# A change to a kernel

A Trainium2 kernel in Tile. Each change is traced through the code before it is run; then its result is given, and at the end why.

## The inputs

From the reference program:

~~~python
D_MODEL = 1024
BATCH = 1
SEQ = 256
DEPTH = 2
HEAD_DIM = 64
BLOCK_Q = 128
A_HEADS = 8
A_KV_HEADS = 2
A_WINDOW = 128
B_HEADS = 8
B_KV_HEADS = 2
CMP_LEN = 32
CMP_STRIDE = 16
CMP_HIDDEN = 256
SLC_BLOCK = 64
SLC_TOPN = 8
B_WINDOW = 256
N_ATT_HEADS = A_HEADS + B_HEADS
A_Q_W = A_HEADS * HEAD_DIM
A_KV_W = A_KV_HEADS * HEAD_DIM
B_Q_W = B_HEADS * HEAD_DIM
B_KV_W = B_KV_HEADS * HEAD_DIM
N_GATES = 3 * B_HEADS
IN_SPLITS = (A_Q_W, A_KV_W, A_KV_W, B_Q_W, B_KV_W, B_KV_W, B_KV_W, B_KV_W, B_KV_W, B_KV_W, N_GATES)
IN_PROJ_W = sum(IN_SPLITS)
ATT_W = N_ATT_HEADS * HEAD_DIM
GMLP_W = D_MODEL
GMLP_GROUPS = 8
GMLP_CHUNK = 128
D_FF = 2816
N_EXPERTS = 8
TOP_K = 2
D_FF_EXPERT = 3584
MOE_BLOCK = 256
DN_ALPHA = (2.0 * DEPTH) ** 0.25
DN_BETA = (8.0 * DEPTH) ** -0.25
LN_EPS = 1e-5
N_EVEN = (DEPTH + 1) // 2
N_ODD = DEPTH // 2
kernel_name = 'hybrid_swa_nsa_gmlp_moe_deepnorm'
~~~

The reference program's inputs, by name, type and shape:

~~~text
x: float32 [1, 256, 1024]
att_w_in: float32 [1, 1024, 2072]
att_sinks: float32 [1, 8]
cmp_pe_k: float32 [1, 32, 64]
cmp_wk1: float32 [1, 2048, 256]
cmp_wk2: float32 [1, 256, 64]
cmp_pe_v: float32 [1, 32, 64]
cmp_wv1: float32 [1, 2048, 256]
cmp_wv2: float32 [1, 256, 64]
att_w_o: float32 [1, 1024, 1024]
ffn_w_gate: float32 [1, 1024, 2816]
ffn_w_up: float32 [1, 1024, 2816]
ffn_w_down: float32 [1, 2816, 1024]
gmlp_w_in: float32 [1, 1024, 2048]
gmlp_ln_g: float32 [1, 1024]
gmlp_ln_b: float32 [1, 1024]
gmlp_w_s: float32 [1, 8, 128, 128]
gmlp_b_s: float32 [1, 8, 128]
gmlp_w_out: float32 [1, 1024, 1024]
moe_w_router: float32 [1, 1024, 8]
moe_w_gate: float32 [1, 8, 1024, 3584]
moe_w_up: float32 [1, 8, 1024, 3584]
moe_w_down: float32 [1, 8, 3584, 1024]
ln_g: float32 [2, 2, 1024]
ln_b: float32 [2, 2, 1024]
~~~

## The kernel

This version passes the check below.

~~~python
import math
from contextlib import ExitStack
import concourse.bass as bass
import concourse.tile as tile
from concourse import mybir
from concourse._compat import with_exitstack
from concourse.masks import make_identity
F32 = mybir.dt.float32
F32R = mybir.dt.float32r
BF16 = mybir.dt.bfloat16
I32 = mybir.dt.int32
AF = mybir.ActivationFunctionType
OP = mybir.AluOpType
AX = mybir.AxisListType
P = 128
T = 256
NB = T // P
D = 1024
KD = D // P
HD = 64
HEADS = 8
N_CMP = 15
FF = 2816
NE = 8
FE = 3584
ALPHA = 4.0 ** 0.25
EPS = 1e-5
NEG = -1.0e30
SLOPES = [2.0 ** (-8.0 * (i + 1) / 16.0) for i in range(16)]
W_BUFS, W_BUFS_LATE, WS_BUFS = 4, 7, 3
def bcast_rows(row, n):
    return bass.AP(tensor=row.tensor, offset=row.offset, ap=[[0, P], [1, n]])
@with_exitstack
def tile_hybrid_gmlp_moe(
    ctx, tc, x, att_w_in, att_sinks, cmp_pe_k, cmp_wk1, cmp_wk2, cmp_pe_v, cmp_wv1, cmp_wv2, att_w_o,
    ffn_w_gate, ffn_w_up, ffn_w_down, gmlp_w_in, gmlp_ln_g, gmlp_ln_b, gmlp_w_s, gmlp_b_s, gmlp_w_out,
    moe_w_router, moe_w_gate, moe_w_up, moe_w_down, ln_g, ln_b, out, taps=None,
):
    nc = tc.nc
    V, S, G, PE = nc.vector, nc.scalar, nc.gpsimd, nc.tensor
    def tap(name, ap):
        if taps and name in taps:
            nc.sync.dma_start(taps[name], ap)
    const = ctx.enter_context(tc.tile_pool(name="const", bufs=1))
    res = ctx.enter_context(tc.tile_pool(name="res", bufs=1))
    stream = ctx.enter_context(tc.tile_pool(name="stream", bufs=1))
    layers = ctx.enter_context(ExitStack())
    trunk = layers.enter_context(tc.tile_pool(name="trunk", bufs=1, side="right", reuse_waits="tile"))
    psum = ctx.enter_context(tc.tile_pool(name="psum", bufs=1, space=bass.MemoryType.PSUM))
    def ps_a():
        return psum.tile([P, 512], F32, name="ps_a", tag="a", bufs=4)
    def ps_d():
        return psum.tile([P, 512], F32, name="ps_d", tag="d", bufs=2)
    def ps_t():
        return psum.tile([P, 512], F32, name="ps_t", tag="t", bufs=2)
    rings = {"w": [0, [(stream, W_BUFS)]], "s": [0, [(stream, WS_BUFS)]]}
    def slot(name):
        ring = rings[name]
        at = ring[0] % sum(n for _, n in ring[1])
        ring[0] += 1
        for pool, n in ring[1]:
            if at < n:
                return pool, n
            at -= n
    def load_w(src, a, b):
        pool, n = slot("w")
        w = pool.tile([P, a, b], F32, name="w", tag="w", bufs=n)
        nc.sync.dma_start(w, src)
        return w
    def split_w(w, a, b, lo_engine=None):
        pool, n = slot("s")
        wh = pool.tile([P, a, b], F32R, name="wh", tag="wh", bufs=n)
        wl = pool.tile([P, a, b], F32R, name="wl", tag="wl", bufs=n)
        S.copy(wh, w)
        (lo_engine or V).tensor_tensor(wl, w, wh.bitcast(F32), op=OP.subtract)
        return wh, wl
    def weights(src, a, b, lo_engine=None):
        return split_w(load_w(src, a, b), a, b, lo_engine)
    def split_into(hi, lo, src):
        S.copy(hi, src)
        V.tensor_tensor(lo, src, hi.bitcast(F32), op=OP.subtract)
    x_nat = res.tile([P, NB, D], F32, name="x_nat", tag="x", bufs=1)
    for b in range(NB):
        nc.sync.dma_start(x_nat[:, b, :], x[0, b * P:(b + 1) * P, :])
    ident = const.tile([P, P], F32)
    make_identity(nc, ident)
    neg_half = const.tile([P, 1], F32)
    V.memset(neg_half, -0.5)
    def new_T():
        hi = trunk.tile([P, KD, T], F32R, name="xth", tag="xth", bufs=1)
        lo = trunk.tile([P, KD, T], F32R, name="xtl", tag="xtl", bufs=1)
        return hi, lo
    def transpose_block(hi, lo, nat, b):
        for g in range(KD // 4):
            pt = ps_t()
            for i in range(4):
                k = 4 * g + i
                PE.transpose(pt[:, i * P:(i + 1) * P], nat[:, b, k * P:(k + 1) * P], ident)
            split_into(hi[:, 4 * g:4 * g + 4, b * P:(b + 1) * P], lo[:, 4 * g:4 * g + 4, b * P:(b + 1) * P],
                       pt.rearrange("p (k t) -> p k t", t=P))
    def ln_params(g_row, b_row, pool, tag="ln_gb"):
        gb = pool.tile([P, 2, D], F32, name="ln_gb", tag=tag, bufs=1)
        G.dma_start(gb[:, 0, :], bcast_rows(g_row, D))
        G.dma_start(gb[:, 1, :], bcast_rows(b_row, D))
        return gb
    def layer_norm(dst, src, gb):
        st = res.tile([P, 2, 6], F32, name="ln_st", tag="ln_st", bufs=2)
        mv = res.tile([P, 2], F32, name="ln_mv", tag="ln_mv", bufs=2)
        rs = res.tile([P, 1], F32, name="ln_rs", tag="ln_rs", bufs=2)
        for j in range(2):
            V.bn_stats(st[:, j, :], src[:, j * 512:(j + 1) * 512])
        V.bn_aggr(mv, st)
        V.tensor_scalar(mv[:, 1:2], mv[:, 1:2], EPS, None, op0=OP.add)
        G.tensor_tensor(rs, mv[:, 1:2], neg_half, op=OP.pow)
        V.scalar_tensor_tensor(dst, src, mv[:, 0:1], gb[:, 0, :], op0=OP.subtract, op1=OP.mult)
        V.scalar_tensor_tensor(dst, dst, rs, gb[:, 1, :], op0=OP.mult, op1=OP.add)
    def residual(z, nat, accs, b):
        for h in range(2):
            sl = slice(h * 512, (h + 1) * 512)
            V.scalar_tensor_tensor(z[:, b, sl], nat[:, b, sl], ALPHA, accs[b][h], op0=OP.mult, op1=OP.add)
    def mm_rows(accs, lhs_h, lhs_l, parts, first, last):
        n = sum(len(ks) for _, _, ks in parts)
        for b in range(NB):
            ts = slice(b * P, (b + 1) * P)
            at = 0
            for wh, wl, ks in parts:
                for i, k in enumerate(ks):
                    at += 1
                    for half, acc in enumerate(accs[b]):
                        hs = slice(half * 512, (half + 1) * 512)
                        PE.matmul(acc, lhs_h[:, k, ts], wh[:, i, hs], start=first and at == 1, stop=False)
                        PE.matmul(acc, lhs_l[:, k, ts], wh[:, i, hs], start=False, stop=False)
                        PE.matmul(acc, lhs_h[:, k, ts], wl[:, i, hs], start=False, stop=last and at == n)
    def rows_2k(w, g):
        return weights(w[g * 256:(g + 1) * 256, :].rearrange("(k p) c -> p k c", p=P), 2, D)
    def square_rows(accs, lhs_h, lhs_l, w, order):
        for n, grp in enumerate(order):
            parts = [(*rows_2k(w, g), (2 * g, 2 * g + 1)) for g in grp]
            mm_rows(accs, lhs_h, lhs_l, parts, n == 0, n == len(order) - 1)
    def mm_cols(acc, lhs_h, lhs_l, w, js):
        wh, wl = w
        for k in range(KD):
            PE.matmul(acc, wh[:, k, js], lhs_h[:, k, :], start=k == 0, stop=False)
            PE.matmul(acc, wh[:, k, js], lhs_l[:, k, :], start=False, stop=False)
            PE.matmul(acc, wl[:, k, js], lhs_h[:, k, :], start=False, stop=k == KD - 1)
    xth, xtl = new_T()
    for b in range(NB):
        transpose_block(xth, xtl, x_nat, b)
    with ExitStack() as actx:
        att = actx.enter_context(tc.tile_pool(name="att", bufs=1, side="right", reuse_waits="tile"))
        o_t = att.tile([P, 2 * HEADS // 2, T], F32, name="o_t")
        w_in = att_w_in[0]
        dist = att.tile([P, T], F32, name="dist")
        G.iota(dist, pattern=[[-1, T]], base=P, channel_multiplier=1, allow_small_or_imprecise_dtypes=True)
        neg_a = att.tile([P, T], F32, name="neg_a")
        neg_b = att.tile([P, T], F32, name="neg_b")
        V.tensor_scalar(neg_b, dist, 0.0, NEG, op0=OP.is_lt, op1=OP.mult)
        V.tensor_scalar(neg_a, dist, float(P), NEG, op0=OP.is_ge, op1=OP.mult)
        V.tensor_tensor(neg_a, neg_a, neg_b, op=OP.add)
        dist_c = att.tile([P, NB, 16], F32, name="dist_c")
        G.iota(dist_c, pattern=[[P, NB], [-16, 16]], base=-31, channel_multiplier=1,
               allow_small_or_imprecise_dtypes=True)
        neg_c = att.tile([P, NB, 16], F32, name="neg_c")
        V.tensor_scalar(neg_c, dist_c, 0.0, NEG, op0=OP.is_lt, op1=OP.mult)
        bias_c = att.tile([P, NB, HEADS, 16], F32, name="bias_c")
        for h in range(HEADS):
            V.scalar_tensor_tensor(bias_c[:, :, h, :], dist_c, -SLOPES[HEADS + h], neg_c, op0=OP.mult, op1=OP.add)
        bias = att.tile([P, 2 * HEADS, T], F32, name="bias", tag="bias", bufs=1)
        for h in range(HEADS):
            V.scalar_tensor_tensor(bias[:, h, :], dist, -SLOPES[h], neg_a, op0=OP.mult, op1=OP.add)
        for h in range(HEADS, 2 * HEADS):
            G.tensor_scalar(bias[:, h, :], dist, -SLOPES[h], None, op0=OP.mult)
            G.tensor_tensor(bias[:, h, :], bias[:, h, :], neg_b, op=OP.add)
        sel = att.tile([HD, 32], F32, name="sel")
        V.tensor_tensor(sel, ident[0:HD, 0:32], ident[0:HD, 32:64], op=OP.add)
        q_s = att.tile([P, HEADS, T], F32R, name="q_sa"), att.tile([P, HEADS, T], F32R, name="q_sb")
        k_d = {n: att.tile([P, 2, 2, T], F32R, name=f"k_{n}") for n in "aws"}
        v_s = {n: att.tile([P, NB, 2, P], F32R, name=f"v_{n}") for n in "aws"}
        def proj(w, j):
            acc = ps_a()
            mm_cols(acc[:, :T], xth, xtl, w, slice(j * P, (j + 1) * P))
            return acc[:, :T]
        def w_slab(c0, lo_engine=G):
            return weights(w_in[:, c0:c0 + 256].rearrange("(k p) c -> p k c", p=P), KD, 256, lo_engine)
        def put_q(dst, acc, hp):
            for r in range(2):
                own, other = slice(r * HD, r * HD + HD), slice((1 - r) * HD, (2 - r) * HD)
                h = 2 * hp + r
                S.mul(dst[own, h, :], acc[own, :], HD ** -0.5)
                V.scalar_tensor_tensor(dst[other, h, :], acc[own, :], HD ** -0.5, dst[own, h, :].bitcast(F32),
                                       op0=OP.mult, op1=OP.subtract)
        def put_k(dst, acc):
            for kv in range(2):
                own, other = slice(kv * HD, kv * HD + HD), slice((1 - kv) * HD, (2 - kv) * HD)
                hi = dst[own, kv, 0, :]
                S.copy(hi, acc[own, :])
                S.copy(dst[other, kv, 0, :], acc[own, :])
                V.tensor_tensor(dst[own, kv, 1, :], acc[own, :], hi.bitcast(F32), op=OP.subtract)
                V.tensor_tensor(dst[other, kv, 1, :], acc[own, :], hi.bitcast(F32), op=OP.subtract)
        def put_v(dst, acc):
            vt = att.tile([P, T], F32, name="vt", tag="vt", bufs=2)
            S.copy(vt, acc)
            pt = ps_t()
            for kb in range(NB):
                PE.transpose(pt[:, kb * P:(kb + 1) * P], vt[:, kb * P:(kb + 1) * P], ident)
            pv = pt[:, :T].rearrange("p (b h d) -> p b h d", b=NB, h=2)
            split_into(dst[:, :, :, 0:HD], dst[:, :, :, HD:P], pv)
        def dense_group(q, kd, vs, bias_h, kv, qb, acc, first, last, sink, gate4):
            nk = P * (qb + 1)
            c0 = T - nk
            s_sb = att.tile([P, 4, T], F32, name="s_sb", tag="s_sb", bufs=2)
            st = att.tile([P, 4, 4], F32, name="st", tag="st", bufs=3)
            for pr in range(2):
                sp = ps_a()
                for i in range(2):
                    h4 = 2 * pr + i
                    o = sp[:, i * T:(i + 1) * T]
                    lq = q[:, 4 * kv + h4, qb * P:(qb + 1) * P]
                    PE.matmul(o, lq, kd[:, kv, 0, :], start=True, stop=False)
                    PE.matmul(o, lq, kd[:, kv, 1, :], start=False, stop=True)
                for i in range(2):
                    h4 = 2 * pr + i
                    V.tensor_tensor_reduce(out=s_sb[:, h4, :nk], in0=sp[:, i * T:i * T + nk],
                                           in1=bias[:, bias_h + 4 * kv + h4, c0:T], scale=1.0, scalar=-3.0e38,
                                           op0=OP.add, op1=OP.max, accum_out=st[:, 0, h4:h4 + 1])
            m, den, f, es = st[:, 0, :], st[:, 1, :], st[:, 2, :], st[:, 3, :]
            if sink is not None:
                V.tensor_tensor(m, m, sink, op=OP.max)
                V.tensor_tensor(es, sink, m, op=OP.subtract)
                S.activation(es, es, AF.Exp)
            V.tensor_scalar(m, m, -1.0, None, op0=OP.mult)
            for h4 in range(4):
                S.activation(s_sb[:, h4, :nk], s_sb[:, h4, :nk], AF.Exp, bias=m[:, h4:h4 + 1],
                             accum_out=den[:, h4:h4 + 1])
            if sink is not None:
                V.tensor_tensor(den, den, es, op=OP.add)
            V.reciprocal(f, den)
            if gate4 is not None:
                V.tensor_tensor(f, f, gate4, op=OP.mult)
            for h4 in range(4):
                V.tensor_scalar(s_sb[:, h4, :nk], s_sb[:, h4, :nk], f[:, h4:h4 + 1], None, op0=OP.mult)
            for kb in range(qb + 1):
                pt = ps_t()
                for h4 in range(4):
                    PE.transpose(pt[:, h4 * P:(h4 + 1) * P], s_sb[:, h4, kb * P:(kb + 1) * P], ident)
                ph = att.tile([P, 512], F32R, name="ph", tag="ph", bufs=2)
                pl = att.tile([P, 512], F32R, name="pl", tag="pl", bufs=2)
                split_into(ph, pl, pt)
                PE.matmul(acc, vs[:, kb, kv, :], ph, start=first and kb == 0, stop=False)
                PE.matmul(acc, vs[:, kb, kv, :], pl, start=False, stop=last and kb == qb)
        def put_o(acc, h0, qb):
            tmp = att.tile([HD, 512], F32, name="o_tmp", tag="o_tmp", bufs=1)
            S.copy(tmp, acc[HD:P, :])
            for r in range(2):
                pick = lambda t: t.rearrange("p (c r q) -> p c r q", r=2, q=P)[:, :, r, :]
                V.tensor_tensor(o_t[r * HD:(r + 1) * HD, h0 // 2:h0 // 2 + 2, qb * P:(qb + 1) * P],
                                pick(acc[0:HD, :]), pick(tmp), op=OP.add)
        w = w_slab(1792, V)
        sinks = att.tile([P, HEADS], F32, name="sinks")
        nc.sync.dma_start(sinks, bcast_rows(att_sinks[0], HEADS))
        w_gates = att.tile([P, KD, 24], F32, name="w_gates")
        nc.sync.dma_start(w_gates, w_in[:, 2048:2072].rearrange("(k p) c -> p k c", p=P))
        pe_nat = att.tile([16, 2, P], F32, name="pe_nat")
        w2 = att.tile([P, 2, 2, HD], F32, name="w2")
        for i, (pe, wc) in enumerate(((cmp_pe_k, cmp_wk2), (cmp_pe_v, cmp_wv2))):
            nc.sync.dma_start(pe_nat[:, i, :], pe[0].rearrange("(l r) d -> l (r d)", r=2))
            nc.sync.dma_start(w2[:, i, :, :], wc[0].rearrange("(j p) d -> p j d", p=P))
        put_k(k_d["w"], proj(w, 0))
        put_v(v_s["w"], proj(w, 1))
        def attend_a(kv):
            for qb in range(NB):
                acc = ps_d()
                dense_group(q_s[0], k_d["a"], v_s["a"], 0, kv, qb, acc, True, True, sinks[:, 4 * kv:4 * kv + 4], None)
                put_o(acc, 4 * kv, qb)
        def project_q(dst, s, c0, lo_engine=G):
            w = w_slab(c0 + 256 * s, lo_engine)
            for j in range(2):
                put_q(dst, proj(w, j), 2 * s + j)
        project_q(q_s[1], 0, 768)
        wgh = att.tile([P, KD, 24], F32R, name="wgh")
        wgl = att.tile([P, KD, 24], F32R, name="wgl")
        split_into(wgh, wgl, w_gates)
        g_ps = ps_a()
        mm_cols(g_ps[0:24, :T], xth, xtl, (wgh, wgl), slice(0, 24))
        gt = att.tile([24, T], F32, name="gt", tag="vt", bufs=2)
        S.copy(gt, g_ps[0:24, :T])
        pt = ps_t()
        for b in range(NB):
            PE.transpose(pt[:, b * 24:(b + 1) * 24], gt[:, b * P:(b + 1) * P], ident[0:24, 0:24])
        gates = att.tile([P, NB, HEADS, 3], F32, name="gates")
        gates_f = gates.rearrange("p b h g -> p (b h g)")
        S.activation(gates_f, pt[:, 0:48], AF.Exp, scale=-1.0)
        V.tensor_scalar(gates_f, gates_f, 1.0, None, op0=OP.add)
        V.reciprocal(gates_f, gates_f)
        p_c = att.tile([P, NB, HEADS, 16], F32, name="p_c")
        def compressed_probs(kv, qb):
            hs = slice(4 * kv, 4 * kv + 4)
            sp = ps_a()
            for h4 in range(4):
                lq = q_s[1][:, 4 * kv + h4, qb * P:(qb + 1) * P]
                PE.matmul(sp[:, h4 * 16:(h4 + 1) * 16], lq, kc_s[:, 0, kv, :], start=True, stop=False)
                PE.matmul(sp[:, h4 * 16:(h4 + 1) * 16], lq, kc_s[:, 1, kv, :], start=False, stop=True)
            s_c = p_c[:, qb, hs]
            st = att.tile([P, 3, 4], F32, name="st_c", tag="st_c", bufs=2)
            V.tensor_tensor(s_c, sp[:, 0:64].rearrange("p (h c) -> p h c", c=16), bias_c[:, qb, hs], op=OP.add)
            V.tensor_reduce(st[:, 0], s_c, axis=AX.X, op=OP.max)
            V.tensor_scalar(st[:, 0], st[:, 0], -1.0e20, None, op0=OP.max)
            V.tensor_tensor(s_c, s_c, st[:, 0, :, None].to_broadcast([P, 4, 16]), op=OP.subtract)
            S.activation(s_c, s_c, AF.Exp)
            V.tensor_reduce(st[:, 1], s_c, axis=AX.X, op=OP.add)
            V.tensor_scalar(st[:, 2], st[:, 1], 0.0, None, op0=OP.is_equal)
            V.tensor_tensor(st[:, 1], st[:, 1], st[:, 2], op=OP.add)
            V.reciprocal(st[:, 1], st[:, 1])
            V.tensor_tensor(st[:, 1], st[:, 1], gates[:, qb, hs, 0], op=OP.mult)
            V.tensor_tensor(s_c, s_c, st[:, 1, :, None].to_broadcast([P, 4, 16]), op=OP.mult)
        accs_b = {}
        def attend_dense(kv, branch):
            n = {"w": 2, "s": 1}[branch]
            for qb in range(NB):
                if branch == "w":
                    accs_b[kv, qb] = ps_d()
                dense_group(q_s[1], k_d[branch], v_s[branch], HEADS, kv, qb, accs_b[kv, qb], branch == "w", False, None,
                            gates[:, qb, 4 * kv:4 * kv + 4, n])
        def attend_compressed(kv):
            for qb in range(NB):
                acc = accs_b[kv, qb]
                compressed_probs(kv, qb)
                pt = ps_t()
                for h4 in range(4):
                    PE.transpose(pt[0:16, h4 * P:(h4 + 1) * P], p_c[:, qb, 4 * kv + h4, :], ident)
                pch = att.tile([16, 512], F32R, name="pch", tag="ph", bufs=2)
                pcl = att.tile([16, 512], F32R, name="pcl", tag="pl", bufs=2)
                split_into(pch, pcl, pt[0:16, :])
                PE.matmul(acc, vc_s[:, kv, :], pch, start=False, stop=False)
                PE.matmul(acc, vc_s[:, kv, :], pcl, start=False, stop=True)
                put_o(acc, HEADS + 4 * kv, qb)
        attend_dense(0, "w")
        w = w_slab(1536, V)
        put_k(k_d["s"], proj(w, 0))
        put_v(v_s["s"], proj(w, 1))
        attend_dense(0, "s")
        project_q(q_s[1], 1, 768)
        pe_t = att.tile([P, 2, 16], F32, name="pe_t")
        for i in range(2):
            pt = ps_t()
            PE.transpose(pt[:, 0:16], pe_nat[:, i, :], ident[0:16, 0:16])
            S.copy(pe_t[:, i, :], pt[:, 0:16])
        w = w_slab(1280, V)
        wins = []
        for i in range(2):
            acc = proj(w, i)
            win = att.tile([P, 16, 2, 16], F32, name="win", tag="o_tmp", bufs=1)
            win_s = att.tile([P, 16, 2, 2, 16], F32R, name="win_s", tag="win_s", bufs=2)
            V.memset(win, 0.0)
            for h in range(2):
                for lp in range(2):
                    src = acc[h * HD:(h + 1) * HD, lp:lp + 1]
                    src = bass.AP(tensor=src.tensor, offset=src.offset, ap=[src.ap[0], [2, 16], [16, N_CMP]])
                    rows = slice(lp * HD, (lp + 1) * HD)
                    V.tensor_tensor(win[rows, :, h, 0:N_CMP], src,
                                    pe_t[rows, i, :, None].to_broadcast([HD, 16, N_CMP]), op=OP.add)
            split_into(win_s[:, :, 0], win_s[:, :, 1], win)
            wins.append(win_s)
        kc_s = att.tile([P, 2, 2, 16], F32R, name="kc_s")
        vc_s = att.tile([16, 2, P], F32R, name="vc_s")
        for i, w1 in enumerate((cmp_wk1, cmp_wv1)):
            win_s = wins[i]
            hid_ps = ps_a()
            for half in range(2):
                wh, wl = weights(w1[0, half * 1024:(half + 1) * 1024, :].rearrange("(k p) c -> p k c", p=P), KD, 256,
                                 (G, V)[half])
                for k in range(KD):
                    l2 = half * KD + k
                    lw = win_s[:, l2].rearrange("p s h c -> p (s h c)")
                    PE.matmul(hid_ps[0:HD, 0:256], lw, wh[:, k, :], start=l2 == 0, stop=False)
                    PE.matmul(hid_ps[0:HD, 0:256], lw, wl[:, k, :], start=False, stop=l2 == 15)
            hid = att.tile([HD, 256], F32, name="hid", tag="vt", bufs=2)
            S.copy(hid, hid_ps[0:HD, 0:256])
            pt = ps_t()
            for j in range(2):
                PE.matmul(pt[:, j * 32:(j + 1) * 32], hid[:, j * P:(j + 1) * P], sel, start=True, stop=True)
            hg = att.tile([P, 2, 32], F32, name="hg", tag="hg", bufs=1)
            S.activation(hg, pt[:, 0:64].rearrange("p (j c) -> p j c", j=2), AF.Gelu_apprx_tanh)
            if i == 0:
                w2d = att.tile([P, 2, 2, HD], F32, name="w2d")
                for r in range(2):
                    G.tensor_copy(w2d[:, :, r, :], w2[:, 0, :, :])
                pk = ps_t()
                for j in range(2):
                    PE.matmul(pk[:, 0:32], w2d[:, j].rearrange("p r d -> p (r d)"), hg[:, j, :],
                              start=j == 0, stop=j == 1)
                split_into(kc_s[:, 0], kc_s[:, 1], pk[:, 0:32].rearrange("p (h c) -> p h c", h=2))
            else:
                pk = ps_t()
                for h in range(2):
                    for j in range(2):
                        PE.matmul(pk[0:16, h * HD:(h + 1) * HD], hg[:, j, h * 16:(h + 1) * 16], w2[:, 1, j, :],
                                  start=j == 0, stop=j == 1)
                pkv = pk[0:16, 0:P].rearrange("p (h d) -> p h d", h=2)
                split_into(vc_s[:, :, 0:HD], vc_s[:, :, HD:P], pkv)
        attend_compressed(0)
        attend_dense(1, "w")
        attend_dense(1, "s")
        attend_compressed(1)
        w = w_slab(512)
        put_k(k_d["a"], proj(w, 0))
        put_v(v_s["a"], proj(w, 1))
        project_q(q_s[0], 0, 0, V)
        attend_a(0)
        project_q(q_s[0], 1, 0)
        attend_a(1)
        tap("o_t", o_t.rearrange("p c t -> p (c t)"))
        gb = ln_params(ln_g[0, 0], ln_b[0, 0], att, "bias")
        oth, otl = new_T()
        for g in (2, 3, 0, 1):
            split_into(oth[:, 2 * g:2 * g + 2, :], otl[:, 2 * g:2 * g + 2, :], o_t[:, 2 * g:2 * g + 2, :])
        accs = [[ps_a(), ps_a()] for _ in range(NB)]
        square_rows(accs, oth, otl, att_w_o[0], ((2,), (3,), (0, 1)))
        for b in range(NB):
            residual(x_nat, x_nat, accs, b)
            layer_norm(x_nat[:, b, :], x_nat[:, b, :], gb)
    late = ctx.enter_context(tc.tile_pool(name="late", bufs=1, reuse_waits="tile"))
    rings["w"][1].append((late, W_BUFS_LATE))
    xth, xtl = new_T()
    for b in range(NB):
        transpose_block(xth, xtl, x_nat, b)
    with ExitStack() as fctx:
        ffn = fctx.enter_context(tc.tile_pool(name="ffn", bufs=1, side="right", reuse_waits="tile"))
        gb = ln_params(ln_g[0, 1], ln_b[0, 1], ffn)
        n_slab = FF // 256
        accs = None
        hts = [None] * n_slab
        def ffn_up(s):
            cs = slice(s * 256, (s + 1) * 256)
            wg = weights(ffn_w_gate[0, :, cs].rearrange("(k p) c -> p k c", p=P), KD, 256)
            wu = weights(ffn_w_up[0, :, cs].rearrange("(k p) c -> p k c", p=P), KD, 256)
            hh = ffn.tile([P, 2, T], F32R, name="hh", tag="hh", bufs=2)
            hl = ffn.tile([P, 2, T], F32R, name="hl", tag="hl", bufs=2)
            for j in range(2):
                js = slice(j * P, (j + 1) * P)
                g_ps, u_ps = ps_a(), ps_a()
                mm_cols(g_ps[:, :T], xth, xtl, wg, js)
                mm_cols(u_ps[:, :T], xth, xtl, wu, js)
                sg = ffn.tile([P, T], F32, name="sg", tag="sg", bufs=2)
                S.activation(sg, g_ps[:, :T], AF.Silu)
                V.tensor_tensor(sg, sg, u_ps[:, :T], op=OP.mult)
                split_into(hh[:, j, :], hl[:, j, :], sg)
            hts[s] = hh, hl
        def ffn_down(s):
            wh, wl = rows_2k(ffn_w_down[0], s)
            mm_rows(accs, *hts[s], [(wh, wl, (0, 1))], s == 0, s == n_slab - 1)
        for s in range(n_slab + 1):
            if s < n_slab:
                ffn_up(s)
            if s == 0:
                accs = [[ps_t(), ps_t()], [ps_d(), ps_d()]]
            if s > 0:
                ffn_down(s - 1)
        for b in range(NB):
            residual(x_nat, x_nat, accs, b)
            layer_norm(x_nat[:, b, :], x_nat[:, b, :], gb)
    tap("x2", x_nat)
    xth, xtl = new_T()
    for b in range(NB):
        transpose_block(xth, xtl, x_nat, b)
    with ExitStack() as gctx:
        gm = gctx.enter_context(tc.tile_pool(name="gm", bufs=1, side="right", reuse_waits="tile"))
        gb = ln_params(gmlp_ln_g[0], gmlp_ln_b[0], gm)
        ws_nat = gm.tile([P, 8, P], F32, name="ws_nat")
        S.dma_start(ws_nat, gmlp_w_s[0].rearrange("g t s -> t g s"))
        bs_nat = gm.tile([8, P], F32, name="bs_nat")
        S.dma_start(bs_nat, gmlp_b_s[0])
        ws_t = gm.tile([P, 8, P], F32, name="ws_t")
        bs_t = gm.tile([P, 8], F32, name="bs_t")
        G.affine_select(out=ws_nat, in_=ws_nat, pattern=[[0, 8], [-1, P]], compare_op=OP.is_ge, fill=0.0,
                        base=0, channel_multiplier=1)
        for g in range(2):
            pt = ps_t()
            for i in range(4):
                PE.transpose(pt[:, i * P:(i + 1) * P], ws_nat[:, 4 * g + i, :], ident)
            S.copy(ws_t[:, 4 * g:4 * g + 4, :], pt.rearrange("p (g t) -> p g t", g=4))
        pt = ps_t()
        PE.transpose(pt[:, 0:8], bs_nat, ident[0:8, 0:8])
        V.tensor_copy(bs_t, pt[:, 0:8])
        uv = [gm.tile([P, NB, D], F32, name="u"), gm.tile([P, NB, D], F32, name="v")]
        for part in (1, 0):
            for h in range(2):
                c0 = part * D + h * 512
                acc = [[ps_a()] for _ in range(NB)]
                parts = []
                for kh in range(2):
                    src = gmlp_w_in[0, kh * 512:(kh + 1) * 512, c0:c0 + 512]
                    parts.append((*weights(src.rearrange("(k p) c -> p k c", p=P), 4, 512), range(4 * kh, 4 * kh + 4)))
                mm_rows(acc, xth, xtl, parts, True, True)
                for b in range(NB):
                    S.activation(uv[part][:, b, h * 512:(h + 1) * 512], acc[b][0], AF.Gelu_apprx_tanh)
            if part == 1:
                for b in range(NB):
                    layer_norm(uv[1][:, b, :], uv[1][:, b, :], gb)
        u, v = uv
        gb = ln_params(ln_g[1, 0], ln_b[1, 0], gm)
        for pr in range(4):
            mp = ps_a()
            for i in range(2):
                g = 2 * pr + i
                gs = slice(g * P, (g + 1) * P)
                PE.matmul(mp[:, i * T:(i + 1) * T], ws_t[:, g, :], v[:, :, gs], start=True, stop=True)
                V.scalar_tensor_tensor(u[:, :, gs], mp[:, i * T:(i + 1) * T].rearrange("p (c d) -> p c d", c=NB),
                                       bs_t[:, g:g + 1], u[:, :, gs], op0=OP.add, op1=OP.mult)
        xth, xtl = new_T()
        for b in range(NB):
            transpose_block(xth, xtl, u, b)
        accs = [[ps_a(), ps_a()] for _ in range(NB)]
        square_rows(accs, xth, xtl, gmlp_w_out[0], ((0,), (1,), (2, 3)))
        for b in range(NB):
            residual(x_nat, x_nat, accs, b)
            layer_norm(x_nat[:, b, :], x_nat[:, b, :], gb)
    tap("x3", x_nat)
    wr = late.tile([P, KD, NE], F32)
    S.dma_start(wr, moe_w_router[0].rearrange("(k p) e -> p k e", p=P))
    wr_s = late.tile([P, KD, 2, NE], F32R)
    split_into(wr_s[:, :, 0, :], wr_s[:, :, 1, :], wr)
    prio = late.tile([P, NE], F32)
    G.iota(prio, pattern=[[-1, NE]], base=NE, channel_multiplier=0, allow_small_or_imprecise_dtypes=True)
    slots = late.tile([P, P], F32)
    G.iota(slots, pattern=[[1, P]], base=0, channel_multiplier=0, allow_small_or_imprecise_dtypes=True)
    before = late.tile([P, P], BF16)
    ones = late.tile([P, P], BF16)
    V.memset(ones, 1.0)
    V.memset(before, 1.0)
    G.affine_select(out=before, in_=before, pattern=[[1, P]], compare_op=OP.is_gt, fill=0.0, base=0,
                    channel_multiplier=-1)
    sel16 = late.tile([16, NE], F32)
    V.tensor_tensor(sel16, ident[0:16, 0:8], ident[0:16, 8:16], op=OP.add)
    xth, xtl = new_T()
    for b in range(NB):
        transpose_block(xth, xtl, x_nat, b)
    lp = ps_a()
    for k in range(KD):
        lw = wr_s[:, k].rearrange("p s e -> p (s e)")
        PE.matmul(lp[0:16, :T], lw, xth[:, k, :], start=k == 0, stop=False)
        PE.matmul(lp[0:16, :T], lw, xtl[:, k, :], start=False, stop=k == KD - 1)
    lg_t = late.tile([16, T], F32)
    S.copy(lg_t, lp[0:16, :T])
    lp = ps_a()
    for b in range(NB):
        PE.matmul(lp[:, b * NE:(b + 1) * NE], lg_t[:, b * P:(b + 1) * P], sel16, start=True, stop=True)
    lg = late.tile([P, NB, NE], F32)
    V.tensor_copy(lg, lp[:, 0:NB * NE].rearrange("p (b e) -> p b e", b=NB))
    tap("lg", lg)
    def bc(t):
        return t[:, :, None].to_broadcast([P, NB, NE])
    prio_b = prio[:, None, :].to_broadcast([P, NB, NE])
    top = late.tile([P, 2, NB], F32)
    pick = late.tile([P, NB], F32)
    hot = late.tile([P, 2, NB, NE], F32)
    for i in range(2):
        V.tensor_reduce(top[:, i], lg, axis=AX.X, op=OP.max)
        V.tensor_tensor(hot[:, i], lg, bc(top[:, i]), op=OP.is_equal)
        V.tensor_tensor(hot[:, i], hot[:, i], prio_b, op=OP.mult)
        V.tensor_reduce(pick, hot[:, i], axis=AX.X, op=OP.max)
        V.tensor_tensor(hot[:, i], hot[:, i], bc(pick), op=OP.is_equal)
        if i == 0:
            V.scalar_tensor_tensor(lg, hot[:, 0], NEG, lg, op0=OP.mult, op1=OP.add)
    asg = late.tile([P, NB, NE], F32)
    asg_h = late.tile([P, NB, NE], BF16)
    V.tensor_tensor(asg_h, hot[:, 0], hot[:, 1], op=OP.add)
    V.tensor_tensor(asg, hot[:, 0], hot[:, 1], op=OP.add)
    lp = ps_a()
    PE.matmul(lp[:, 0:NE], before, asg_h[:, 0, :], start=True, stop=True)
    PE.matmul(lp[:, NE:2 * NE], ones, asg_h[:, 0, :], start=True, stop=False)
    PE.matmul(lp[:, NE:2 * NE], before, asg_h[:, 1, :], start=False, stop=True)
    rank = late.tile([P, NB, NE], F32)
    V.scalar_tensor_tensor(rank, lp[:, 0:2 * NE].rearrange("p (b e) -> p b e", b=NB), 1.0, asg,
                           op0=OP.add, op1=OP.mult)
    V.tensor_scalar(rank, rank, -1.0, None, op0=OP.add)
    gate = late.tile([P, NB, NE], F32)
    gw = late.tile([P, 2, NB], F32)
    V.tensor_tensor(gw[:, 1], top[:, 1], top[:, 0], op=OP.subtract)
    S.activation(gw[:, 1], gw[:, 1], AF.Exp)
    V.tensor_scalar(gw[:, 0], gw[:, 1], 1.0, None, op0=OP.add)
    V.reciprocal(gw[:, 0], gw[:, 0])
    V.tensor_tensor(gw[:, 1], gw[:, 1], gw[:, 0], op=OP.mult)
    for i in range(2):
        V.tensor_tensor(hot[:, i], hot[:, i], bc(gw[:, i]), op=OP.mult)
    V.tensor_tensor(gate, hot[:, 0], hot[:, 1], op=OP.add)
    lp = ps_a()
    for b in range(NB):
        PE.matmul(lp[:, 0:NE], ones, asg_h[:, b, :], start=b == 0, stop=b == NB - 1)
    over = late.tile([P, NE], F32)
    n_over = late.tile([P, 1], F32)
    n_over_i = late.tile([P, 1], I32)
    V.tensor_scalar(over, lp[:, 0:NE], float(P), None, op0=OP.is_gt)
    V.tensor_reduce(n_over, over, axis=AX.X, op=OP.add)
    V.tensor_copy(n_over_i, n_over)
    layers.close()
    moe = ctx.enter_context(tc.tile_pool(name="moe", bufs=1, side="right", reuse_waits="tile"))
    takes = moe.tile([P, NB, NE, P], F32, name="takes", tag="takes", bufs=1)
    for e in range(NE):
        for b in range(NB):
            V.tensor_scalar(takes[:, b, e, :], slots, rank[:, b, e:e + 1], None, op0=OP.is_equal)
    yacc = moe.tile([P, NB, D], F32, name="yacc")
    for b in range(NB):
        G.tensor_scalar(yacc[:, b, :], x_nat[:, b, :], ALPHA, None, op0=OP.mult)
    def gather(take):
        xh = moe.tile([P, KD, P], F32R, name="xh", tag="xh", bufs=2)
        xl = moe.tile([P, KD, P], F32R, name="xl", tag="xl", bufs=2)
        for g in range(KD // 4):
            pt = ps_t()
            for i in range(4):
                k = 4 * g + i
                for b in range(NB):
                    PE.matmul(pt[:, i * P:(i + 1) * P], x_nat[:, b, k * P:(k + 1) * P], take[b],
                              start=b == 0, stop=b == NB - 1)
            split_into(xh[:, 4 * g:4 * g + 4, :], xl[:, 4 * g:4 * g + 4, :], pt.rearrange("p (k t) -> p k t", t=P))
        back = moe.tile([P, T], F32R, name="back", tag="back", bufs=2)
        pt = ps_t()
        for b in range(NB):
            PE.transpose(pt[:, b * P:(b + 1) * P], take[b], ident)
        S.copy(back, pt[:, :T])
        return xh, xl, back
    n_slab = FE // 512
    def expert_up(w_gate, w_up, s, xh, xl):
        pss = []
        for w in (w_gate, w_up):
            acc = ps_a()
            for kh in range(2):
                src = w[kh * 512:(kh + 1) * 512, s * 512:(s + 1) * 512]
                wh, wl = weights(src.rearrange("(k p) c -> p k c", p=P), 4, 512)
                for i in range(4):
                    k = 4 * kh + i
                    PE.matmul(acc, xh[:, k, :], wh[:, i, :], start=k == 0, stop=False)
                    PE.matmul(acc, xh[:, k, :], wl[:, i, :], start=False, stop=False)
                    PE.matmul(acc, xl[:, k, :], wh[:, i, :], start=False, stop=k == KD - 1)
            pss.append(acc)
        sg = moe.tile([P, 512], F32, name="sg", tag="sg", bufs=2)
        S.activation(sg, pss[0], AF.Silu)
        V.tensor_tensor(sg, sg, pss[1], op=OP.mult)
        return sg
    def expert_turn(sg):
        pt = ps_t()
        for i in range(4):
            PE.transpose(pt[:, i * P:(i + 1) * P], sg[:, i * P:(i + 1) * P], ident)
        hh = moe.tile([P, 4, P], F32R, name="hh", tag="hh", bufs=2)
        hl = moe.tile([P, 4, P], F32R, name="hl", tag="hl", bufs=2)
        split_into(hh, hl, pt.rearrange("p (k t) -> p k t", t=P))
        return hh, hl
    def expert_down(w_down, s, hh, hl, accs):
        for kh in range(2):
            r0 = s * 512 + kh * 256
            wh, wl = weights(w_down[r0:r0 + 256, :].rearrange("(k p) c -> p k c", p=P), 2, D)
            for i in range(2):
                k = 2 * kh + i
                for half in range(2):
                    hs = slice(half * 512, (half + 1) * 512)
                    PE.matmul(accs[half], hh[:, k, :], wh[:, i, hs], start=s == 0 and k == 0, stop=False)
                    PE.matmul(accs[half], hh[:, k, :], wl[:, i, hs], start=False, stop=False)
                    PE.matmul(accs[half], hl[:, k, :], wh[:, i, hs], start=False, stop=s == n_slab - 1 and k == 3)
    def combine(accs, back, gate_of):
        yh = moe.tile([P, D], F32R, name="yh", tag="yh", bufs=1)
        yl = moe.tile([P, D], F32R, name="yl", tag="yl", bufs=1)
        for half in range(2):
            hs = slice(half * 512, (half + 1) * 512)
            split_into(yh[:, hs], yl[:, hs], accs[half])
        for b in range(NB):
            for half in range(2):
                hs = slice(half * 512, (half + 1) * 512)
                pt = ps_t()
                PE.matmul(pt, back[:, b * P:(b + 1) * P], yh[:, hs], start=True, stop=False)
                PE.matmul(pt, back[:, b * P:(b + 1) * P], yl[:, hs], start=False, stop=True)
                V.scalar_tensor_tensor(yacc[:, b, hs], pt, gate_of(b), yacc[:, b, hs], op0=OP.mult, op1=OP.add)
    def run_experts(todo):
        gathered = [None] * len(todo)
        late_down = None
        for n, (w_gate, w_up, w_down, take, gate_of) in enumerate(todo):
            if n == 0:
                gathered[0] = gather(take)
            xh, xl, back = gathered[n]
            accs = None
            for s in range(n_slab):
                sg = expert_up(w_gate, w_up, s, xh, xl)
                if late_down:
                    late_down()
                if s == 0:
                    accs = [ps_d(), ps_d()]
                hh, hl = expert_turn(sg)
                if s == 4 and n + 1 < len(todo):
                    gathered[n + 1] = gather(todo[n + 1][3])
                def late_down(w=w_down, s=s, hh=hh, hl=hl, accs=accs, back=back, gate_of=gate_of):
                    expert_down(w, s, hh, hl, accs)
                    if s == n_slab - 1:
                        combine(accs, back, gate_of)
        late_down()
    run_experts([(moe_w_gate[0, e], moe_w_up[0, e], moe_w_down[0, e], [takes[:, b, e, :] for b in range(NB)],
                  lambda b, e=e: gate[:, b, e:e + 1]) for e in range(NE)])
    max_over = NB * P * 2 // (P + 1)
    n_reg = nc.values_load(n_over_i[0:1, 0:1], min_val=0, max_val=max_over,
                           skip_runtime_bounds_check_because="2 * 256 assignments, over 128 for each counted expert")
    with tc.For_i(0, n_reg, 1):
        o_hot = late.tile([P, NE], F32, name="o_hot")
        o_pick = late.tile([P, 1], F32, name="o_pick")
        o_id = late.tile([P, 1], I32, name="o_id")
        o_mix = late.tile([P, 2, NB, NE], F32, name="o_mix")
        o_sel = late.tile([P, 2, NB], F32, name="o_sel")
        V.tensor_tensor(o_hot, over, prio, op=OP.mult)
        V.tensor_reduce(o_pick, o_hot, axis=AX.X, op=OP.max)
        V.tensor_scalar(o_hot, o_hot, o_pick, None, op0=OP.is_equal)
        V.tensor_tensor(over, over, o_hot, op=OP.subtract)
        V.tensor_scalar(o_pick, o_pick, -1.0, float(NE), op0=OP.mult, op1=OP.add)
        V.tensor_copy(o_id, o_pick)
        hot_b = o_hot[:, None, :].to_broadcast([P, NB, NE])
        V.tensor_tensor(o_mix[:, 0], rank, hot_b, op=OP.mult)
        V.tensor_tensor(o_mix[:, 1], gate, hot_b, op=OP.mult)
        V.tensor_reduce(o_sel, o_mix, axis=AX.X, op=OP.add)
        V.tensor_scalar(o_sel[:, 0], o_sel[:, 0], -float(P), None, op0=OP.add)
        o_take = moe.tile([P, NB, P], F32, name="o_take", tag="takes", bufs=1)
        for b in range(NB):
            V.tensor_scalar(o_take[:, b, :], slots, o_sel[:, 0, b:b + 1], None, op0=OP.is_equal)
        e_reg = nc.values_load(o_id[0:1, 0:1], engines=[mybir.EngineType.SP], min_val=0, max_val=NE - 1,
                               skip_runtime_bounds_check_because="the picked entry is one of 1 to 8")
        w3 = [w[0, bass.ds(e_reg, 1)].rearrange("o r c -> (o r) c") for w in (moe_w_gate, moe_w_up, moe_w_down)]
        run_experts([(*w3, [o_take[:, b, :] for b in range(NB)], lambda b: o_sel[:, 1, b:b + 1])])
    gb = ln_params(ln_g[1, 1], ln_b[1, 1], moe, "takes")
    for b in range(NB):
        layer_norm(yacc[:, b, :], yacc[:, b, :], gb)
        nc.sync.dma_start(out[0, b * P:(b + 1) * P, :], yacc[:, b, :])
_INS = ["x", "att_w_in", "att_sinks", "cmp_pe_k", "cmp_wk1", "cmp_wk2", "cmp_pe_v", "cmp_wv1", "cmp_wv2", "att_w_o",
        "ffn_w_gate", "ffn_w_up", "ffn_w_down", "gmlp_w_in", "gmlp_ln_g", "gmlp_ln_b", "gmlp_w_s", "gmlp_b_s",
        "gmlp_w_out", "moe_w_router", "moe_w_gate", "moe_w_up", "moe_w_down", "ln_g", "ln_b"]
def kernel(**inputs):
    import numpy as np
    import concourse.bacc as bacc
    from concourse.bass_utils import run_bass_kernel_spmd
    nc = bacc.Bacc("TRN2", target_bir_lowering=False, num_devices=1)
    arrays, args = {}, []
    for name in _INS:
        a = np.ascontiguousarray(np.asarray(inputs[name]))
        arrays[f"in_{name}_dram"] = a
        args.append(nc.dram_tensor(f"in_{name}_dram", a.shape, mybir.dt.from_np(a.dtype), kind="ExternalInput").ap())
    out = nc.dram_tensor("out_0_dram", (1, T, D), F32, kind="ExternalOutput").ap()
    with tile.TileContext(nc) as tc:
        tile_hybrid_gmlp_moe(tc, *args, out)
    r = run_bass_kernel_spmd(nc, [arrays], core_ids=[0])
    return r.results[0]["out_0_dram"]
~~~

## The check

Each version is built for the chip and then run in the instruction-level simulator with its race detector on. The run must end, and the outputs must be finite and agree with the reference within bounds. A version can fail by a data race, a semaphore race, a deadlock, NaN or inf, wrong values, a read of memory that it has not written, or a refusal by the build. The simulator fills memory that was never written with NaN and refuses most reads of bytes that still belong to an earlier tile. Tile gives a tile its slot at its first write; tiles of one tag take their slots in the order in which the code first writes them, while other ready work may be reordered; a deadlock over slots is found when the kernel is built.

## Change 1, to the kernel above

~~~diff
--- before.py
+++ after.py
@@ -62,20 +62,20 @@
             if at < n:
                 return pool, n
             at -= n
-    def load_w(src, a, b):
+    def weights(src, a, b, lo_engine=V, loads=1, cuts=1):
         pool, n = slot("w")
         w = pool.tile([P, a, b], F32, name="w", tag="w", bufs=n)
-        nc.sync.dma_start(w, src)
-        return w
-    def split_w(w, a, b, lo_engine=None):
+        for i in range(loads):
+            sl = slice(i * a // loads, (i + 1) * a // loads)
+            nc.sync.dma_start(w[:, sl, :], src[:, sl, :])
         pool, n = slot("s")
         wh = pool.tile([P, a, b], F32R, name="wh", tag="wh", bufs=n)
         wl = pool.tile([P, a, b], F32R, name="wl", tag="wl", bufs=n)
-        S.copy(wh, w)
-        (lo_engine or V).tensor_tensor(wl, w, wh.bitcast(F32), op=OP.subtract)
+        for i in range(cuts):
+            sl = slice(i * a // cuts, (i + 1) * a // cuts)
+            S.copy(wh[:, sl, :], w[:, sl, :])
+            lo_engine.tensor_tensor(wl[:, sl, :], w[:, sl, :], wh[:, sl, :].bitcast(F32), op=OP.subtract)
         return wh, wl
-    def weights(src, a, b, lo_engine=None):
-        return split_w(load_w(src, a, b), a, b, lo_engine)
     def split_into(hi, lo, src):
         S.copy(hi, src)
         V.tensor_tensor(lo, src, hi.bitcast(F32), op=OP.subtract)
@@ -180,8 +180,8 @@
             acc = ps_a()
             mm_cols(acc[:, :T], xth, xtl, w, slice(j * P, (j + 1) * P))
             return acc[:, :T]
-        def w_slab(c0, lo_engine=G):
-            return weights(w_in[:, c0:c0 + 256].rearrange("(k p) c -> p k c", p=P), KD, 256, lo_engine)
+        def w_slab(c0, lo_engine=G, loads=1):
+            return weights(w_in[:, c0:c0 + 256].rearrange("(k p) c -> p k c", p=P), KD, 256, lo_engine, loads, 2)
         def put_q(dst, acc, hp):
             for r in range(2):
                 own, other = slice(r * HD, r * HD + HD), slice((1 - r) * HD, (2 - r) * HD)
@@ -208,7 +208,7 @@
         def dense_group(q, kd, vs, bias_h, kv, qb, acc, first, last, sink, gate4):
             nk = P * (qb + 1)
             c0 = T - nk
-            s_sb = att.tile([P, 4, T], F32, name="s_sb", tag="s_sb", bufs=2)
+            s_sb = att.tile([P, 4, T], F32, name="s_sb", tag="s_sb", bufs=3)
             st = att.tile([P, 4, 4], F32, name="st", tag="st", bufs=3)
             for pr in range(2):
                 sp = ps_a()
@@ -255,7 +255,7 @@
                 pick = lambda t: t.rearrange("p (c r q) -> p c r q", r=2, q=P)[:, :, r, :]
                 V.tensor_tensor(o_t[r * HD:(r + 1) * HD, h0 // 2:h0 // 2 + 2, qb * P:(qb + 1) * P],
                                 pick(acc[0:HD, :]), pick(tmp), op=OP.add)
-        w = w_slab(1792, V)
+        w = w_slab(1792, V, 2)
         sinks = att.tile([P, HEADS], F32, name="sinks")
         nc.sync.dma_start(sinks, bcast_rows(att_sinks[0], HEADS))
         w_gates = att.tile([P, KD, 24], F32, name="w_gates")
@@ -368,7 +368,7 @@
             hid_ps = ps_a()
             for half in range(2):
                 wh, wl = weights(w1[0, half * 1024:(half + 1) * 1024, :].rearrange("(k p) c -> p k c", p=P), KD, 256,
-                                 (G, V)[half])
+                                 (G, V)[half], 1, 2)
                 for k in range(KD):
                     l2 = half * KD + k
                     lw = win_s[:, l2].rearrange("p s h c -> p (s h c)")
@@ -380,7 +380,17 @@
             for j in range(2):
                 PE.matmul(pt[:, j * 32:(j + 1) * 32], hid[:, j * P:(j + 1) * P], sel, start=True, stop=True)
             hg = att.tile([P, 2, 32], F32, name="hg", tag="hg", bufs=1)
-            S.activation(hg, pt[:, 0:64].rearrange("p (j c) -> p j c", j=2), AF.Gelu_apprx_tanh)
+            hz = hg.rearrange("p j c -> p (j c)")
+            he = att.tile([P, 64], F32, name="he", tag="he", bufs=1)
+            V.tensor_copy(hz, pt[:, 0:64])
+            V.tensor_tensor(he, hz, hz, op=OP.mult)
+            V.tensor_scalar(he, he, 0.044715, 1.0, op0=OP.mult, op1=OP.add)
+            V.tensor_tensor(he, he, hz, op=OP.mult)
+            V.tensor_scalar(he, he, -50.0, None, op0=OP.max)
+            S.activation(he, he, AF.Exp, scale=-2.0 * math.sqrt(2.0 / math.pi))
+            V.tensor_scalar(he, he, 1.0, None, op0=OP.add)
+            V.reciprocal(he, he)
+            V.tensor_tensor(hz, hz, he, op=OP.mult)
             if i == 0:
                 w2d = att.tile([P, 2, 2, HD], F32, name="w2d")
                 for r in range(2):
~~~

### Trace

1. Hunks in order.
- `weights` absorbs `load_w` and `split_w`. It gains `loads` and `cuts`, touching ring tags `w`, `wh`, `wl` and the dim-1 slices of `w`, `src`, `wh`, `wl`. The default engine is now `V` rather than None.
- `w_slab` gains `loads=1` and always passes `cuts` 2.
- `s_sb` goes from `bufs=2` to `bufs=3`, SBUF only.
- `w_slab(1792, V, 2)` makes two loads into one tile.
- The `cmp_wk1`/`cmp_wv1` weights get `loads` 1, `cuts` 2.
- The Gelu activation on `hg` is replaced by a view `hz`, a new tile `he` (tag `he`, one slot), eight Vector instructions and one Exp.

2. Names. Are the removed helpers still called? `load_w` and `split_w` appear only inside the old `weights`. Every other caller (`rows_2k`, `ffn_up`, the gMLP parts, `expert_up`, `expert_down`) passes `src, a, b` and falls to `lo_engine=V`. `V` is bound on the kernel's first lines, before the `def`. `math` is imported.

3. Slices. With `loads=2`, a=8: i=0 gives `slice(0, 4)`, i=1 gives `slice(4, 8)`. With cuts=2 the same pair results. With one piece, a=2, 4 or 8 gives the full range. `src` has been rearranged to `p k c`, and its k extent is a in each caller: 1024 rows/128 = 8 for w_slab and the w1 halves, 512/128 = 4, 256/128 = 2. Every element of `w`, `wh`, `wl` is therefore written before mm_cols reads k=0..7. For the dynamic expert the added index is the full static slice over an already offset pattern; it changes no address.

4. Two DMAs into one tile. The first is `w[:, 0:4, :]`, the second `w[:, 4:8, :]`, disjoint bytes. Could a Scalar copy of the second half run after only the first DMA? The copy names `w[:, 4:8, :]`, whose writer is the second DMA, and Tile tracks the dependency on it and generates the wait. DMA completions are not ordered by queue, as the Trainium skill's DMA page states, but each reader's wait goes to its own writer. The slot is released only after all accessors of the tile. Each piece still has 128 partitions and 1 KiB runs, so nothing is unusual in shape.

5. Split pieces. Trip 0: `S.copy(wh[:, 0:4, :], ...)`, then subtract `wl[:, 0:4, :]` on G or V. Trip 1 works on 4:8. G reads `w` and `wh` in SBUF, never PSUM. Both of its inputs start at partition 0. G's second instruction reads nothing that its first wrote, so the core-to-core hazard between consecutive Pool instructions does not arise. The Scalar-to-G dependency is cross-engine and tracked per access.

6. Ring order. The call order of `slot("w")` and then `slot("s")` per weight is the same as before. In `w_slab(1792, V, 2)` only one `w` slot is taken, since `slot` sits outside the loop. The tile's first write is DMA 0, so slot order is unchanged. Can the finer cuts make a cycle over slots? The `wh` first write needs only a loaded `w` plus old readers of its slot, which are earlier matmuls. No new backward dependency appears.

7. Space, in bytes per partition, rounding each tile to 32. The added size is 4096 for `s_sb` and 256 for `he`.
- stream: w 4×8192 = 32768, wh 24576, wl 24576: 81920.
- const: 512 + 32 = 544.
- res: x_nat 8192, ln_st 128, ln_mv 64, ln_rs 64: 8448.
- trunk: 16384.
- att: o_t 8192; dist, neg_a, neg_b 3072; dist_c, neg_c 256; bias_c 1024; bias 16384; sel 128; q 16384; k 12288; v 6144. Subtotal 63872.
- vt 2048; s_sb 12288; st 192; ph and pl 8192; o_tmp 2048. Subtotal 88640.
- sinks 32; w_gates 768; pe_nat 1024; w2 1024; wgh, wgl 1536; gates 192; p_c 1024; st_c 128; pe_t 128. Subtotal 94496.
- win_s 8192; kc_s 256; vc_s 1024; hg 256; he 256; w2d 1024. Total 105504.

Sum: 81920 + 544 + 8448 + 16384 + 105504 = 212800. The Trainium skill's SBUF page gives 224 KiB less 16 KiB of descriptor scratch, 212992. So by that figure 192 bytes remain. By the printed lines it fits; a hidden reservation by the builder above 192 bytes would tip it, and no printed line shows one. The later phases have no new tile: the expert phase, the heaviest of them, is near 207 thousand bytes.

8. Third `s_sb` slot. Groups rotate 0, 1, 2, 0. Each group's tile is written by tensor_tensor_reduce for `h4` 0..3 over `:nk`. With qb=0 it writes 0:128 and reads kb=0 columns 0:128 only; with qb=1, 0:256 in full. A fresh third slot holds no needed data, so NaN outside `:nk` is never read. `st` already had three slots. For a group with no sink, `es` is unwritten and unread.

9. Pool overlap. `late` opens after `actx` closes and may cover former att bytes, more of them now by 4352. The pool has `reuse_waits="tile"`, so its first writes wait on the earlier users; this is the mechanism already there for the former overlap.

10. The new gelu. `hz` is `[P, 64]` over `hg [P, 2, 32]`, contiguous, and matches `pt[:, 0:64]`, where the j=0 and j=1 matmuls write 0:32 and 32:64. tensor_copy reads one PSUM input into fp32 SBUF, which is legal. Then he = z², then 0.044715 z² + 1, then times z: z + 0.044715 z³. Exp with scale −2·0.79788 = −1.5958 gives e^(−2u). Adding 1, inverting and multiplying by z gives z·sigmoid(2u), equal to z·0.5(1+tanh u), the tanh form.

11. Range. For z very negative, u is clamped at −50: exponent 79.8, e^79.8 ≈ 4.5e34, below fp32's 3.4e38. The reciprocal ≈ 2e-35 is normal, and the product is near 0. For z large positive, Exp gives 0, 1+0=1, result z. No inf times 0 occurs. The clamp is a max, which bounds the right side because the scale is negative.

12. Ordering in that chain. Consecutive Vector instructions read what the last wrote; the skill warns that this needs a semaphore, and Tile supplies the waits from the tracked accesses. V to S to V through `he` is tracked likewise. `hz` is a view of the same tile `hg`, so matmul reads of `hg[:, j, :]` wait for the last multiply. For i=1, the first write of `hg` waits for i=0's pk matmuls, which precede it and depend on nothing from i=1, through `w2d` and `w2`. `he` is free after the i=0 product. No cycle forms.

13. Weighing. Correctness suspicions close on the slices, on the algebra and on tile tracking. The thin point is space, at most 192 bytes of room for the grown `s_sb`. The riskiest new access is the two-DMA load of slab 1792, closed by `S.copy(wh[:, sl, :], w[:, sl, :])` naming exactly the half it reads. A pass is forecast, with a space refusal as the main alternative.

Verdict before the run: it passes the check (chance of passing: 84 in 100).

### Result

The version passed the check.

## Why change 1 passed

A near version produced NaN or inf:

~~~text
NonfiniteError: dt.float32@he_813_set:[[64, 128], [1, 64]]_acted has 2 nonfinite elements, 0.0244140625%
~~~

From that version to this one:

~~~diff
--- before.py
+++ after.py
@@ -387,4 +387,5 @@
             V.tensor_scalar(he, he, 0.044715, 1.0, op0=OP.mult, op1=OP.add)
             V.tensor_tensor(he, he, hz, op=OP.mult)
+            V.tensor_scalar(he, he, -50.0, None, op0=OP.max)
             S.activation(he, he, AF.Exp, scale=-2.0 * math.sqrt(2.0 / math.pi))
             V.tensor_scalar(he, he, 1.0, None, op0=OP.add)
~~~

The weak place is the hand-built gelu on `hg`. `S.activation(he, he, AF.Exp, scale=-2.0 * math.sqrt(2.0 / math.pi))` multiplies z + 0.044715 z³ by about -1.5958. Fp32 exp overflows above about 88.7, so any value below about -55.6 (z near -10.1) gives inf.

`V.tensor_scalar(he, he, -50.0, None, op0=OP.max)` keeps the exponent at or below 79.8. The result is then at most about 4.5e34, its reciprocal about 2e-35 is still a normal number, and the product with z is negligible, as true gelu is there.

The near version differs only by lacking that line. Its message names `he` with the suffix `_acted` and shape `[64, 128], [1, 64]`, likely the Exp output: 2 of 8192 elements, which is 0.0244140625%. Without the clamp, 1 + inf inverts to 0 and z times 0 is finite, so the output could have stayed right. The rule that decides is the checker's, taken from the message: a nonfinite result of an activation fails.

The earlier kernel used `AF.Gelu_apprx_tanh` directly and had no separate Exp at this place to overflow.

The edits to `weights` and its callers hold because each split piece names exactly the `sl` it reads and writes, and the pieces cover all of `a`.

On a chip. No chip run of this version is shown, and a pass in the simulator leaves that open.

The trace in hindsight. Step 11 decided it: it found the clamp, its direction and the 79.8 bound, all of which recount correctly. Its words "u is clamped at −50" are false beside the e^(−2u) of step 10: the clamped value is z + 0.044715 z³, and u itself stops at about −39.9. The byte sums of step 7 also recount to 212800, leaving 192 below 212992; the pass settles its doubt about a hidden reservation tipping the space. Step 6 is false in "old readers of its slot, which are earlier matmuls": the earlier subtract also reads `wh` through `wh[:, sl, :].bitcast(F32)`. That subtract precedes those matmuls, so no cycle follows. Step 11 did not say what would fail without the clamp; the near run shows that a nonfinite value in `he` is enough.

To carry over. When a library activation is replaced by a formula with Exp and a reciprocal, bound the exponent from above and check each intermediate for inf at both ends of the input range, even where the final product would come out finite.
